# A change to a kernel

A Trainium2 kernel in Tile for eight cores. Each change is traced through the code before it is run; then its result is given, and at the end why.

## The inputs

From the reference program:

~~~python
D_MODEL = 1024
BATCH = 1
SEQ = 1024
DEPTH = 1
HEAD_DIM = 64
Q_BLOCK = 128
EPS = 1e-6
A_HEADS = 8
A_W = A_HEADS * HEAD_DIM
B_HEADS = 8
B_W = B_HEADS * HEAD_DIM
B_Q_RANK = 256
B_KV_RANK = 128
IDX_HEADS = 8
IDX_DIM = 32
IDX_TOPK_MAX = 256
C_GROUPS = ((128, 1), (512, 4), (2048, 16))
C_HEADS_PER_GROUP = 4
C_HEADS = C_HEADS_PER_GROUP * len(C_GROUPS)
C_W = C_HEADS * HEAD_DIM
IN_WIDTHS = (A_W, A_W, A_W, A_HEADS, A_W,
             B_Q_RANK, B_KV_RANK, IDX_DIM, IDX_HEADS, B_W,
             C_W, C_W, C_W, C_W,
             D_MODEL, D_MODEL, D_MODEL)
D_IN = sum(IN_WIDTHS)
kernel_name = "hybrid_fox_dsa_dilated_gated"
F32 = jnp.float32
_drawn_inputs = setup_float32
def setup_float32(seed: int = 0) -> dict:
    key = jax.random.key(0)
    ks = jax.random.split(key, 16)
    nrm = lambda k, shape, fan_in: jax.random.normal(k, shape, F32) * (fan_in ** -0.5)
    return {
        "x": jax.random.normal(ks[0], (BATCH, SEQ, D_MODEL), F32),
        "norm_g": 1.0 + 0.05 * jax.random.normal(ks[1], (DEPTH, D_MODEL), F32),
        "w_in": nrm(ks[2], (DEPTH, D_MODEL, D_IN), D_MODEL),
        "b_forget": 1.0 + 0.5 * jax.random.normal(ks[3], (DEPTH, A_HEADS), F32),
        "g_cq": 1.0 + 0.05 * jax.random.normal(ks[4], (DEPTH, B_Q_RANK), F32),
        "w_uq": nrm(ks[5], (DEPTH, B_Q_RANK, B_W), B_Q_RANK),
        "w_uq_idx": nrm(ks[6], (DEPTH, B_Q_RANK, IDX_HEADS * IDX_DIM), B_Q_RANK),
        "g_ckv": 1.0 + 0.05 * jax.random.normal(ks[7], (DEPTH, B_KV_RANK), F32),
        "w_ukv": nrm(ks[8], (DEPTH, B_KV_RANK, 2 * HEAD_DIM), B_KV_RANK),
        "w_a": nrm(ks[9], (DEPTH, A_W, D_MODEL), A_W),
        "w_b": nrm(ks[10], (DEPTH, B_W, D_MODEL), B_W),
        "w_c": nrm(ks[11], (DEPTH, C_W, D_MODEL), C_W),
        "w_o": nrm(ks[12], (DEPTH, D_MODEL, D_MODEL), D_MODEL),
        "final_g": 1.0 + 0.05 * jax.random.normal(ks[13], (D_MODEL,), F32),
    }
def setup_float32(seed=0):
    import zlib
    import numpy as np
    out = dict(_drawn_inputs(seed))
    spreads = {}
    factors = {'g_ckv': 6.884}
    for name, (base, spread) in spreads.items():
        noise = np.random.default_rng([zlib.crc32(name.encode()), seed]).standard_normal(out[name].shape)
        drawn = base * np.exp(spread * noise) if base else spread * noise
        out[name] = __import__('jax').numpy.asarray(drawn.astype(out[name].dtype))
    for name, factor in factors.items():
        out[name] = (out[name] * factor).astype(out[name].dtype)
    return out
def setup_inputs():
    return {k: jnp.asarray(v).astype(jnp.bfloat16) for k, v in setup_float32(0).items()}
~~~

## The kernel

This version passes the check below. Parts that the changes do not touch are left out, as marked.

~~~python
import numpy as np
import ml_dtypes
from concourse import mybir
import concourse.bass as bass
from contextlib import ExitStack
from concourse.kernels.custom_comms.mesh import tile_mesh_allgather_device
# ... lines 7 to 12 stand in the diff
NEG = -1e30
EPS = 1e-6
G = [list(range(8))]
WIDTHS = (512, 512, 512, 8, 512, 256, 128, 32, 8, 512, 768, 768, 768, 768, 1024, 1024, 1024)
OFF = [0] + np.cumsum(WIDTHS).tolist()
(QA, KA, VA, FA, ZA, CQ, CKV, KIDX, WIDX, ZB, QC, KC, VC, ZC, GA, GB, GC, _) = OFF
def input_shard_spec():
    return {"x": (None, ("core_a", "core_b", "hbm"), None)}
def _tables():
    q = np.arange(128)[:, None]
    slopes = np.exp2(-8.0 * (np.arange(12) + 1.0) / 12)
    diag = np.where(np.arange(128)[None, :] <= q, 0.0, NEG)
    ct = np.zeros((8, 128, 1152))
    dist = 128 + q - np.arange(256)[None, :]
    band = (dist >= 0) & (dist <= 128)
    j = np.arange(128)
    same = (j[:, None] % 2) == (j[None, :] % 2)
    dd = (j[:, None] - j[None, :]) // 2
    for r in range(8):
        t, p = r // 2, r % 2
        first = band & ((np.arange(256)[None, :] >= 128) | (p == 1))
        ct[r, :, 0:256] = np.where(first, -slopes[t] * dist, NEG)
        ct[r, :, 256:512] = np.where(band, -slopes[t] * dist, NEG)
        for qo in range(2):
            for k_o in range(2):
                d1 = 2 * (j[:, None] - j[None, :]) + qo - k_o
                o = 512 + 256 * qo + 128 * k_o
                ct[r, :, o:o + 128] = np.where((d1 >= 0) & (d1 <= 128), -slopes[4 + t] * 4.0 * d1, NEG)
# ... lines 41 to 47 stand in the diff
    kaug[32] = pos % 8
    qaug = np.zeros((33, 8, 128))
    for h in range(8):
        qaug[0, h] = qaug[32, h] = 2.0 ** -(h + 1)
    u8 = np.triu(np.ones((8, 8)), 1)
    b = lambda a: np.ascontiguousarray(a).astype(ml_dtypes.bfloat16)
    f = lambda a: np.ascontiguousarray(a).astype(np.float32)
    return dict(ident=b(np.eye(128)), identf=f(np.eye(128)), diag=b(diag), ct=f(ct), cm=b(cm),
                kaug=b(kaug), qaug=b(qaug.reshape(33, 1024)), u8=f(u8))
def kernel(tc, ins, outs):
    nc = tc.nc
    T = {k: nc.inline_tensor(v, name="tab_" + k) for k, v in _tables().items()}
    x = ins["x"][0]
    w_in = ins["w_in"][0].rearrange("(t p) d -> p t d", p=128)
    out = outs[0]
    pid = nc.sync.partition_id()
    ppid = nc.tensor.partition_id()
    par = ppid % 2
    spar = pid % 2
    th = pid // 2
    with tc.sbuf_pool(name="sb", bufs=1) as sb, \
            tc.sbuf_pool(name="wk", bufs=2) as wk, \
            tc.psum_pool(name="big", bufs=2) as big, \
# ... lines 71 to 77 stand in the diff
                flip[0] ^= 1
                eng = "a" if flip[0] else "v"
            if eng == "a":
                return nc.scalar.copy(o, i)
            return nc.vector.tensor_copy(o, i)
        def bigt():
            return big.tile([128, 1024], F32, name="bigt")
        def smt():
            return smp.tile([128, 512], F32, name="smt")
        def tpt():
            return tpp.tile([128, 8, 128], BF, name="tpt")
        def lgt():
            return wk.tile([128, 1024], F32, name="lg", bufs=3)
        def Pt():
            return wk.tile([128, 1024], BF, name="P", bufs=3)
        def ptt():
            return wk.tile([128, 8, 128], BF, name="pt", bufs=3)
        def weave(*specs):
            live = [[g, n] for g, n in specs]
            while live:
                for e in list(live):
                    for _ in range(e[1]):
                        if next(e[0], "end") == "end":
                            live.remove(e)
                            break
        def run(g):
            for _ in g:
                pass
        nc.scalar.preload_act_table_set("natural_log_exp_and_others")
        hT = sb.tile([128, 1024, 8], BF, name="hT", tag="hT")
        kvg = sb.tile([128, 8, 256], BF, name="kvg")
# ... lines 109 to 112 left out
        cc = es.enter_context(tc.collective(replica_groups=G, shared_outs=[hT[:], kvg[:], gr[:], yar[:], ycr[:]], sems=5))
        sems = list(cc.sems)
        def send(dst, src, whole, ns, **pat):
            sem = sems.pop(0)
            inc = cc.remote_dma_broadcast_einops(dst, src, remote_sem=sem, **pat)
            cc.wait_inc(sem, inc, acquire=[whole[:]], expected_ns=ns)
        xo = sb.tile([128, 1024], BF, name="xo")
        nc.sync.dma_start(out=xo[:], in_=x)
        ident = sb.tile([128, 128], BF, name="ident")
        nc.scalar.dma_start(out=ident[:], in_=T["ident"][:, :])
        gbc = sb.tile([128, 1024], BF, name="gbc", tag="fgb")
        nc.sync.dma_start(out=gbc[:], in_=ins["norm_g"][0].partition_broadcast(128))
        w424 = sb.tile([128, 8, 512], BF, name="w424", tag="w424")
        nc.sync.dma_start(out=w424[:, :, 0:424], in_=w_in[:, :, CQ:ZB])
        cqbc = sb.tile([128, 256], BF, name="cqbc")
        nc.scalar.dma_start(out=cqbc[:], in_=ins["g_cq"][0].partition_broadcast(128))
        ckvbc = sb.tile([128, 128], BF, name="ckvbc")
        nc.scalar.dma_start(out=ckvbc[:], in_=ins["g_ckv"][0].partition_broadcast(128))
# ... lines 131 to 175 stand in the diff
        for e in range(2):
# ... lines 177 to 233 stand in the diff
        nc.sync.dma_start(out=kTb[64:97, :], in_=T["kaug"][:, :])
        yc = sb.tile([128, 8, 102], F32, name="yc")
        nc.gpsimd.memset(yc[:], 0.0)
        c12 = dr.tile([1024, 68], F32, name="c12")
        nc.sync.dma_start(out=c12[:, :].rearrange("(s p) f -> p s f", p=128), in_=yc[:, :, 0:68])
        wa = sb.tile([128, 4, 1024], BF, name="wa", tag="w424")
        nc.sync.dma_start(out=wa[:], in_=ins["w_a"][0].rearrange("(t p) d -> p t d", p=128))
        wc = sb.tile([128, 6, 1024], BF, name="wc")
        nc.sync.dma_start(out=wc[:], in_=ins["w_c"][0].rearrange("(t p) d -> p t d", p=128))
# ... lines 243 to 246 left out
        def aqk_gen():
            for c in range(2):
                ps = smt()
                for k in range(8):
                    nc.tensor.matmul(ps[:], w1[:, k, 0:128], hT[:, 512 * c:512 * c + 512, k], start=(k == 0), stop=(k == 7))
                    if k == 3:
                        yield
                nc.scalar.mul(qTA[0:64, c * 512:(c + 1) * 512], ps[0:64, :], 0.125)
# ... lines 255 to 263 stand in the diff
        t = tpt()
        for i in range(4):
# ... lines 266 to 291 stand in the diff
        fr = sb.tile([128, 8], F32, name="fr")
        def va_gen():
            for r0, n in ((0, 3), (3, 3), (6, 2)):
                ps = smt()
                psv = ps[:, 0:129 * n].rearrange("p (a d) -> p a d", a=n)
                for a in range(n):
                    for k in range(8):
# ... lines 299 to 319 stand in the diff
                nc.tensor.matmul(b[0:64, c * 512:(c + 1) * 512], wukv[:, 0:64], kvg[:, 4 * c:4 * c + 4, 0:128], start=True, stop=True)
            copy(kTb[0:64, :], b[0:64, :], "a")
            ps = smt()
            psv = ps[:].rearrange("p (k d) -> p k d", k=8)
            for k in range(8):
                nc.tensor.matmul(psv[:, k, :], kvg[:, k, 0:128], wukv[:, 64:128], start=True, stop=True)
            copy(vb[:, :, 0:64], psv, "a")
            yield
            ps = smt()
            psv = ps[:].rearrange("p (i q) -> p i q", i=4)
            for i in range(4):
                for k in range(2):
                    nc.tensor.matmul(psv[:, i, :], wuq[:, k, i * 128:(i + 1) * 128], cqT[:, k, :], start=(k == 0), stop=(k == 1))
            qv = qTb[:].rearrange("p (i e) q -> p i e q", e=2)
            nc.scalar.mul(qv[0:64, :, 0, :], psv[0:64, :, :], 0.125)
            nc.scalar.mul(qv[0:64, :, 1, :], psv[64:128, :, :], 0.125)
            yield
        vb = sb.tile([128, 8, 65], BF, name="vb")
        nc.gpsimd.memset(vb[:, :, 64:65], 1.0)
        def forget_gen():
            lf = sb.tile([128, 8], F32, name="lf")
            f1 = sb.tile([128, 8], F32, name="f1")
            nc.vector.tensor_scalar(fr[:], fr[:], bfg[:], None, A.add)
            nc.scalar.activation(f1[:], fr[:], F.Abs)
            nc.scalar.activation(f1[:], f1[:], F.Exp, scale=-1.0)
            nc.scalar.activation(f1[:], f1[:], F.Ln, bias=onet[:])
            nc.vector.scalar_tensor_tensor(lf[:], fr[:], 0.0, f1[:], A.min, A.subtract)
            yield
# ... lines 348 to 352 left out
            nc.vector.tensor_tensor_scan(cs[:], lft[:], lft[:], 0.0, A.add, A.bypass)
            yield
# ... lines 355 to 358 left out
            nc.vector.tensor_scalar(cs[:], cs[:], base[:], -1.0, A.add, A.mult)
            ch = sb.tile([8, 2, 128], BF, name="ch")
            nc.vector.tensor_copy(ch[:, 0, :], cs[:])
            nc.vector.tensor_tensor(ch[:, 1, :], cs[:], ch[:, 0, :], A.subtract)
            nc.gpsimd.dma_start(out=kTA[64:65, :].rearrange("a (b q) -> a b q", b=8), in_=ch[:, 0, :])
            nc.gpsimd.dma_start(out=kTA[96:97, :].rearrange("a (b q) -> a b q", b=8), in_=ch[:, 1, :])
            yield
        gz = sb.tile([128, 8, 608], BF, name="gz")
        def gate_gen():
            for rr in range(8):
                ps = smt()
                for k in range(8):
# ... lines 371 to 378 stand in the diff
                nc.scalar.activation(gz[:, rr, 224:608], ps[:, 0:384], F.Tanh, scale=0.5)
                yield
# ... lines 381 to 404 stand in the diff
            u = sb.tile([128, 1], F32, name="u")
            ju = sb.tile([128, 1024], U16, name="ju")
            nc.vector.memset(cand[:], 32768.0)
            for bit in range(15, -1, -1):
                v = float(1 << bit)
                nc.vector.tensor_scalar(ju[:], sq[:], cand[:], 0.0, A.is_ge, A.add, accum_out=cnt[:])
# ... lines 411 to 418 stand in the diff
        kT0 = sb.tile([64, 640], BF, name="kT0")
        qT1 = sb.tile([64, 512], BF, name="qT1")
        kT1 = sb.tile([64, 512], BF, name="kT1")
        qT2 = sb.tile([64, 512], BF, name="qT2")
        kT2 = sb.tile([64, 512], BF, name="kT2")
        v12 = sb.tile([128, 4, 130], BF, name="v12")
        for c in (64, 129):
            nc.gpsimd.memset(v12[:, :, c:c + 1], 1.0)
        h2 = hT[:].rearrange("p (i m b) k -> p k b m i", m=4, b=2)
        def cproj_gen():
            prev = 896 - par * 512
            ps = smt()
# ... lines 431 to 437 stand in the diff
                nc.tensor.matmul(ps[0:64, 0:128], w1[:, k, 192:256], hT[:, bass.ds(prev, 128), k], start=(k == 0), stop=(k == 7))
            copy(kT0[:, 0:128], ps[0:64, 0:128], "a")
            yield
            for c0, qT, kT in ((256, qT1, kT1), (384, qT2, kT2)):
                ps = smt()
# ... lines 443 to 449 stand in the diff
                psv = ps[:, 0:256].rearrange("p (a d) -> p a d", a=2)
                for a in range(2):
                    for k in range(8):
                        nc.tensor.matmul(psv[:, a, :], h2[:, k, bass.ds(par, 1), a0 + a, :], w1[:, k, 641:769], start=(k == 0), stop=(k == 7))
                copy(v12[:, a0:a0 + 2, :].rearrange("p a (g d) -> p a g d", g=2)[:, :, :, 0:64], psv.rearrange("p a (g d) -> p a g d", g=2), "a")
                yield
        def trans(P, nb, eng):
            t = tpt()
            for i in range(nb):
                nc.tensor.transpose(t[:, i, :], P[:, i * 128:(i + 1) * 128], ident[:])
            pt = ptt()
            copy(pt[:, 0:nb, :], t[:, 0:nb, :], eng)
            return pt
        ya = sb.tile([128, 8, 64], BF, name="ya")
        def aatt_gen():
            rc = sb.tile([128, 8], F32, name="rc")
            nmA = sb.tile([128, 8], F32, name="nmA")
            st = {}
            def second(i):
                st["t", i] = trans(st.pop(i), i + 1, "a" if i % 2 else "v")
            def third(i):
                pt = st.pop(("t", i))
                pv = smt() if i % 4 == 0 else st["pv"]
                st["pv"] = pv
                for kb in range(i + 1):
                    nc.tensor.matmul(pv[:, (i % 4) * 128:(i % 4) * 128 + 65], pt[:, kb, :], vA[:, kb, :], start=(kb == 0), stop=(kb == i))
                if i % 4 == 3:
                    pvv = pv[:].rearrange("p (b d) -> p b d", b=4)
                    i0 = i - 3
                    nc.vector.reciprocal(rc[:, i0:i0 + 4], pvv[:, :, 64])
                    nc.vector.tensor_tensor(ya[:, i0:i0 + 4, :], pvv[:, :, 0:64], rc[:, i0:i0 + 4].unsqueeze(2).broadcast_to([128, 4, 64]), A.mult)
            for i in range(8):
                W = (i + 1) * 128
                b = bigt()
                for c in range(0, W, 512):
                    e = min(W, c + 512)
                    last = e == W
                    nc.tensor.matmul(b[:, c:e], qTA[:, i * 128:(i + 1) * 128], kTA[:, c:e], start=True, stop=not last)
                    if last:
                        nc.tensor.matmul(b[:, W - 128:W], ident[:], diag[:], start=False, stop=True)
                nc.vector.tensor_reduce(nmA[:, i:i + 1], b[:, 0:W], X, A.max, negate=True)
                P = Pt()
                nc.scalar.activation(P[:, 0:W], b[:, 0:W], F.Exp, bias=nmA[:, i:i + 1])
                st[i] = P
                yield
                if i:
                    second(i - 1)
                if i > 1:
                    third(i - 2)
            yield
            second(7)
            third(6)
            yield
            third(7)
            send(yar[:], ya[:], yar, 3000, rearrange="R P S F -> S P R F")
        def catt_gen():
# ... lines 506 to 511 left out
            for i in range(4):
                vb0 = [v0[:, bass.ds(prevb if i == 0 else par * 4 + (i - 1), 1), :], v0[:, bass.ds(par * 4 + i, 1), :]]
                jobs.append((qT0[:, i * 128:(i + 1) * 128], kT0[:, i * 128:i * 128 + 256], 256, 0 if i == 0 else 256, vb0))
# ... lines 515 to 520 left out
            def first(g):
                b = bigt()
                P = Pt()
                lg = lgt()
# ... lines 525 to 531 left out
                for n in range(4):
# ... lines 533 to 535 left out
                    nc.vector.tensor_tensor_reduce(out=lg[:, o:o + W], in0=b[:, o:o + W], in1=ctab[:, tb:tb + W], op0=A.add, op1=A.min, scale=-1.0, scalar=3e38, accum_out=nm[:, c:c + 1])
                    nc.scalar.activation(P[:, o:o + W], lg[:, o:o + W], F.Exp, bias=nm[:, c:c + 1], scale=-1.0)
                return P, pos
            def second(g, P, pos):
                t = tpt()
                s = 0
                for n in range(4):
                    W = jobs[4 * g + n][2]
                    for a in range(W // 128):
                        nc.tensor.transpose(t[:, s, :], P[:, pos[n] + a * 128:pos[n] + (a + 1) * 128], ident[:])
                        s += 1
                pt = ptt()
                copy(pt[:, 0:s, :], t[:, 0:s, :], "a")
# ... lines 549 to 562 left out
            for n, g in enumerate((1, 2, 0)):
                st[g] = first(g)
                yield
                if n:
                    gp = (1, 2, 0)[n - 1]
                    second(gp, *st[gp])
                    if gp == 2:
                        nc.sync.dma_start(out=cv[bass.ds(spar, 1)].rearrange("a i t f -> (a i) t f"), in_=co[:].rearrange("p t g f -> p t (g f)"))
                        nc.sync.dma_start(out=yc[:, :, 34:102], in_=c12[:, :].rearrange("(s p) f -> p s f", p=128))
            yield
            second(0, *st[0])
            nc.sync.dma_start(out=yc[:, bass.ds(spar * 4, 4), 0:34], in_=co0[:])
            send(ycr[:], yc[:], ycr, 4000, rearrange="R P S F -> S P R F")
            yield
        yzb = sb.tile([128, 512], BF, name="yzb")
        ybn = sb.tile([128, 8, 64], BF, name="ybn")
        def batt_gen():
            nmB = sb.tile([128, 8], F32, name="nmB")
            rcB = sb.tile([128, 8], F32, name="rcB")
            st = {}
            def second(h):
                st["t", h] = trans(st.pop(h), 8, "a" if h % 4 else "v")
            def third(h):
                pt = st.pop(("t", h))
                pv = smt() if h % 4 == 0 else st["pv"]
                st["pv"] = pv
                for kb in range(8):
                    nc.tensor.matmul(pv[:, (h % 4) * 128:(h % 4) * 128 + 65], pt[:, kb, :], vb[:, kb, :], start=(kb == 0), stop=(kb == 7))
                if h % 4 == 3:
                    pvv = pv[:].rearrange("p (b d) -> p b d", b=4)
                    h0 = h - 3
                    nc.vector.reciprocal(rcB[:, h0:h0 + 4], pvv[:, :, 64])
                    nc.vector.tensor_tensor(ybn[:, h0:h0 + 4, :], pvv[:, :, 0:64], rcB[:, h0:h0 + 4].unsqueeze(2).broadcast_to([128, 4, 64]), A.mult)
            for h in range(8):
                b = bigt()
                for c in range(2):
                    nc.tensor.matmul(b[:, c * 512:(c + 1) * 512], qTb[:, h, :], kTb[:, c * 512:(c + 1) * 512], start=True, stop=True)
                lg = lgt()
                nc.vector.tensor_tensor_reduce(out=lg[:], in0=b[:], in1=mb[:], op0=A.add, op1=A.min, scale=-1.0, scalar=3e38, accum_out=nmB[:, h:h + 1])
                P = Pt()
                nc.scalar.activation(P[:], lg[:], F.Exp, bias=nmB[:, h:h + 1], scale=-1.0)
                st[h] = P
                yield
                if h:
                    second(h - 1)
                if h > 1:
                    third(h - 2)
            yield
            second(7)
            third(6)
            yield
            third(7)
        yT = sb.tile([128, 14, 128], BF, name="yT")
        macc = sb.tile([128, 1024], F32, name="macc", tag="acc")
        gv = lambda c: gr[:, :, 224 + 128 * c:352 + 128 * c]
        v8 = lambda ap: ap.rearrange("p (a d) -> p a d", a=8)
        def branch(yz, c0, n, wt):
            t = tpt()
            for i in range(n):
                nc.tensor.transpose(t[:, i, :], yz[:, i * 128:(i + 1) * 128], ident[:])
            copy(yT[:, c0:c0 + n, :], t[:, 0:n, :])
            b = bigt()
# ... lines 625 to 630 left out
        def abranch():
            nc.vector.tensor_tensor(yza[:].rearrange("p (s d) -> p s d", s=8), yar[:], gr[:, :, 0:64], A.mult)
            return branch(yza, 0, 4, wa)
        def cbranch():
            fv = ycr[:].rearrange("p (t e) (g f) -> p e g t f", e=2, g=3)
            md = sb.tile([128, 2, 12], F32, name="md")
            for v in range(2):
                nc.vector.tensor_tensor(md[:, v, :].rearrange("p (g t) -> p g t", g=3), fv[:, 0, :, :, 32 + v], fv[:, 1, :, :, 32 + v], A.add)
            ov = ycr[:].rearrange("p (t e) (g f) -> p g e t f", e=2, g=3)
            oc = sb.tile([128, 12, 64], BF, name="oc")
            for g in range(3):
                nc.vector.tensor_tensor(oc[:, 4 * g:4 * g + 4, :], ov[:, g, 0, :, 0:32].bitcast(BF), ov[:, g, 1, :, 0:32].bitcast(BF), A.add)
            nmx = sb.tile([128, 4], F32, name="nmx")
            mgt = md[:, 1, :].rearrange("p (g t) -> p t g", g=3)
            nc.vector.tensor_reduce(nmx[:], mgt, X, A.min)
            ee = sb.tile([128, 12], F32, name="ee")
            eg = ee[:].rearrange("p (g t) -> p g t", g=3)
            nc.vector.tensor_tensor(eg, nmx[:].unsqueeze(1).broadcast_to([128, 3, 4]), md[:, 1, :].rearrange("p (g t) -> p g t", g=3), A.subtract)
            nc.scalar.activation(ee[:], ee[:], F.Exp)
            dd = sb.tile([128, 12], F32, name="dd")
            nc.vector.tensor_tensor(dd[:], ee[:], md[:, 0, :], A.mult)
            ssum = sb.tile([128, 4], F32, name="ssum")
            nc.vector.tensor_reduce(ssum[:], dd[:].rearrange("p (g t) -> p t g", g=3), X, A.add)
            nc.vector.reciprocal(ssum[:], ssum[:])
            nc.vector.tensor_tensor(eg, eg, ssum[:].unsqueeze(1).broadcast_to([128, 3, 4]), A.mult)
            gc_ = lgt()
            nc.vector.tensor_tensor(gc_[:, 0:768].rearrange("p (h d) -> p h d", h=12), oc[:], ee[:].unsqueeze(2).broadcast_to([128, 12, 64]), A.mult)
            nc.vector.tensor_tensor(yzc[:].rearrange("p (r d) -> p r d", r=8), gc_[:, 0:768].rearrange("p (r d) -> p r d", r=8), gr[:, :, 128:224], A.mult)
            b = branch(yzc, 8, 6, wc)
            mt = lgt()
            nc.vector.scalar_tensor_tensor(v8(mt[:]), gv(2), 1.0, v8(b[:]), A.add, A.mult)
            nc.vector.tensor_tensor(macc[:], macc[:], mt[:], A.add)
        gg = gate_gen()
# ... lines 664 to 690 stand in the diff
        cbranch()
        b = abranch()
        mg = sb.tile([128, 1024], BF, name="mg", tag="lo")
        mT = sb.tile([128, 8, 128], BF, name="mT")
        mt = lgt()
        for e in range(2):
            h5 = slice(512 * e, 512 * e + 512)
            v4 = lambda ap: ap.rearrange("p (a d) -> p a d", a=4)
            nc.vector.scalar_tensor_tensor(v4(mt[:, h5]), gv(0)[:, 4 * e:4 * e + 4, :], 1.0, v4(b[:, h5]), A.add, A.mult)
            nc.vector.tensor_tensor(mg[:, h5], macc[:, h5], mt[:, h5], A.add)
            t = tpt()
            for k in range(4):
                nc.tensor.transpose(t[:, k, :], mg[:, (4 * e + k) * 128:(4 * e + k + 1) * 128], ident[:])
            copy(mT[:, 4 * e:4 * e + 4, :], t[:, 0:4, :], "a")
        b = bigt()
# ... lines 706 to 709 left out
        yo = lgt()
        yg = lgt()
        of = sb.tile([128, 1024], BF, name="of", tag="hi")
        junk = wk.tile([128, 1024], BF, name="junk", bufs=1)
        ssf = sb.tile([128, 2], F32, name="ssf")
        rsf = sb.tile([128, 1], F32, name="rsf")
        for e in range(2):
            h5 = slice(512 * e, 512 * e + 512)
            nc.vector.scalar_tensor_tensor(yo[:, h5], b[:, h5], 0.25, xo[:, h5], A.mult, A.add)
            nc.scalar.activation(junk[:, h5], yo[:, h5], F.Square, accum_out=ssf[:, e:e + 1])
            nc.vector.tensor_tensor(yg[:, h5], yo[:, h5], fgb[:, h5], A.mult)
        nc.vector.tensor_tensor(rsf[:], ssf[:, 0:1], ssf[:, 1:2], A.add)
        nc.scalar.activation(rsf[:], rsf[:], F.Ln, bias=epst[:], scale=1.0 / 1024)
        nc.scalar.activation(rsf[:], rsf[:], F.Exp, scale=-0.5)
        nc.vector.tensor_scalar(of[:, 0:512], yg[:, 0:512], rsf[:], None, A.mult)
        nc.scalar.mul(of[:, 512:1024], yg[:, 512:1024], rsf[:])
        es.close()
        og = sb.tile([128, 8, 1024], BF, name="og", tag="w1")
        tile_mesh_allgather_device(tc, og[:], of[:], "R p f -> S p R f", replica_groups=G)
        nc.sync.dma_start(out=out[0].rearrange("(r p) d -> p r d", p=128), in_=og[:])
~~~

## The check

Each version is built for the chip and then run in the instruction-level simulator with its race detector on. The run must end, and the outputs must be finite and agree with the reference within bounds. A version can fail by a data race, a semaphore race, a deadlock, NaN or inf, wrong values, a read of memory that it has not written, or a refusal by the build. The simulator fills memory that was never written with NaN and refuses most reads of bytes that still belong to an earlier tile. Tile gives a tile its slot at its first write; tiles of one tag take their slots in the order in which the code first writes them, while other ready work may be reordered; a deadlock over slots is found when the kernel is built.

## Change 1, to the kernel above

~~~diff
--- before.py
+++ after.py
@@ -7,6 +7,7 @@
 BF = mybir.dt.bfloat16
 F32 = mybir.dt.float32
 U16 = mybir.dt.uint16
+H16 = mybir.dt.float16
 A = mybir.AluOpType
 F = mybir.ActivationFunctionType
 X = mybir.AxisListType.X
@@ -41,7 +42,7 @@
         ct[r, :, 1024:1152] = np.where(same & (dd >= 0), -slopes[8 + t] * 16.0 * dd, NEG)
     cm = np.zeros((8, 128, 1024))
     for r in range(8):
-        cm[r] = np.where(np.arange(1024)[None, :] <= 128 * r + q, 0.0, NEG)
+        cm[r] = np.where(np.arange(1024)[None, :] <= 128 * r + q, 0.0, -1e20)
     kaug = np.zeros((33, 1024))
     pos = np.arange(1024)
     kaug[0] = (pos // 8) * 8
@@ -71,7 +72,7 @@
             tc.psum_pool(name="tp", bufs=2) as tpp, \
             tc.psum_pool(name="sm", bufs=2) as smp, \
             tc.tile_pool(name="dr", bufs=1, space=bass.MemoryType.DRAM) as dr, \
-            tc.manual_schedule(engines={mybir.EngineType.PE, mybir.EngineType.SP}):
+            tc.manual_schedule(engines={mybir.EngineType.PE, mybir.EngineType.SP, mybir.EngineType.Activation, mybir.EngineType.DVE}):
         flip = [0]
         def copy(o, i, eng=None):
             if eng is None:
@@ -131,45 +132,45 @@
         wuqi = sb.tile([128, 2, 256], BF, name="wuqi")
         nc.scalar.dma_start(out=wuqi[:], in_=ins["w_uq_idx"][0].rearrange("(t p) d -> p t d", p=128))
         w1 = sb.tile([128, 8, 1024], BF, name="w1", tag="w1")
-        for o, c in [(QA, 0), (KA, 64), (VA, 512)]:
-            nc.sync.dma_start(out=w1[:, :, c:c + 64], in_=w_in[:, :, bass.ds(pid * 64 + o, 64)])
-        nc.sync.dma_start(out=w1[:, :, 576:577], in_=w_in[:, :, bass.ds(pid + FA, 1)])
+        def w1load(o, c, idx=pid, n=64):
+            nc.sync.dma_start(out=w1[:, :, c:c + n], in_=w_in[:, :, bass.ds(idx * n + o, n)])
+        w1load(QA, 0)
+        w1load(KA, 64)
+        zw = sb.tile([128, 640], BF, name="zw")
+        nc.vector.memset(zw[:], 0.0)
         epst = sb.tile([128, 1], F32, name="epst")
         nc.vector.memset(epst[:], EPS)
         onet = sb.tile([128, 1], F32, name="onet")
         nc.vector.memset(onet[:], 1.0)
-        def rms(src, n, name):
-            junk = wk.tile([128, 1024], BF, name="junk", bufs=1)
-            ss = sb.tile([128, 1], F32, name="ss" + name)
-            rs = sb.tile([128, 1], F32, name="rs" + name)
-            nc.scalar.activation(junk[:, 0:n], src, F.Square, accum_out=ss[:])
-            nc.scalar.activation(ss[:], ss[:], F.Ln, bias=epst[:], scale=1.0 / n)
-            nc.scalar.activation(rs[:], ss[:], F.Exp, scale=-0.5)
-            return rs
-        zw = sb.tile([128, 640], BF, name="zw")
-        nc.vector.memset(zw[:], 0.0)
         def warm(n):
             for _ in range(n):
                 ps = smt()
                 nc.tensor.matmul(ps[:], zw[:, 0:128], zw[:, 128:640], start=True, stop=True)
-        warm(11)
-        rs0 = rms(xo[:], 1024, "x")
+        warm(9)
+        junk = wk.tile([128, 1024], BF, name="junk", bufs=1)
+        ss0 = sb.tile([128, 1], F32, name="ss0")
+        rs0 = sb.tile([128, 1], F32, name="rs0")
+        nc.scalar.activation(junk[:], xo[:], F.Square, accum_out=ss0[:])
+        nc.scalar.activation(ss0[:], ss0[:], F.Ln, bias=epst[:], scale=1.0 / 1024)
+        nc.scalar.activation(rs0[:], ss0[:], F.Exp, scale=-0.5)
+        gx = lgt()
+        nc.vector.tensor_tensor(gx[:], xo[:], gbc[:], A.mult)
         hi = sb.tile([128, 1024], BF, name="hi", tag="hi")
-        nc.vector.scalar_tensor_tensor(hi[:], xo[:], rs0[:], gbc[:], A.mult, A.mult)
+        lo = sb.tile([128, 1024], BF, name="lo", tag="lo")
         hoT = sb.tile([128, 128, 8], BF, name="hoT")
         hov = hoT[:].rearrange("p r k -> p k r")
+        loT = sb.tile([128, 8, 128], BF, name="loT")
+        hs = [slice(0, 512), slice(512, 1024)]
+        for e in range(2):
+            nc.vector.tensor_scalar(hi[:, hs[e]], gx[:, hs[e]], rs0[:], None, A.mult)
         for e in range(2):
             t = tpt()
             for k in range(4):
                 nc.tensor.transpose(t[:, k, :], hi[:, (4 * e + k) * 128:(4 * e + k + 1) * 128], ident[:])
-            hcp = copy(hov[:, 4 * e:4 * e + 4, :], t[:, 0:4, :], "av"[e])
+            nc.scalar.copy(hov[:, 4 * e:4 * e + 4, :], t[:, 0:4, :])
         send(hT[:].rearrange("p (R r) k -> p R (r k)", R=8), hoT[:].rearrange("p r k -> p (r k)"), hT, 8000, repeat="R p f -> S p R f")
-        hf = lgt()
-        with tc.issue_after(hcp.ins):
-            nc.vector.scalar_tensor_tensor(hf[:], xo[:], rs0[:], gbc[:], A.mult, A.mult)
-        lo = sb.tile([128, 1024], BF, name="lo", tag="lo")
-        nc.vector.tensor_tensor(lo[:], hf[:], hi[:], A.subtract)
-        loT = sb.tile([128, 8, 128], BF, name="loT")
+        for e in range(2):
+            nc.vector.scalar_tensor_tensor(lo[:, hs[e]], gx[:, hs[e]], rs0[:], hi[:, hs[e]], A.mult, A.subtract)
         ps = smt()
         for k in range(8):
             nc.tensor.matmul(ps[:, 0:424], hov[:, k, :], w424[:, k, 0:424], start=(k == 0), stop=False)
@@ -177,57 +178,67 @@
             t = tpt()
             for k in range(4):
                 nc.tensor.transpose(t[:, k, :], lo[:, (4 * e + k) * 128:(4 * e + k + 1) * 128], ident[:])
-            copy(loT[:, 4 * e:4 * e + 4, :], t[:, 0:4, :], "av"[e])
+            nc.vector.tensor_copy(loT[:, 4 * e:4 * e + 4, :], t[:, 0:4, :])
         for k in range(8):
             nc.tensor.matmul(ps[:, 0:424], loT[:, k, :], w424[:, k, 0:424], start=False, stop=(k == 7))
         pj = sb.tile([128, 424], F32, name="pj")
         nc.vector.tensor_copy(pj[:], ps[:, 0:424])
-        ko = KIDX - CQ
+        ko, wo = KIDX - CQ, WIDX - CQ
+        ss2 = sb.tile([128, 2], F32, name="ss2")
+        rs2 = sb.tile([128, 2], F32, name="rs2")
+        nc.scalar.activation(junk[:, 0:128], pj[:, 256:384], F.Square, scale=128.0 ** -0.5, accum_out=ss2[:, 0:1])
+        nc.scalar.activation(junk[:, 128:384], pj[:, 0:256], F.Square, scale=1.0 / 16, accum_out=ss2[:, 1:2])
+        nc.scalar.activation(ss2[:], ss2[:], F.Ln, bias=epst[:])
+        nc.scalar.activation(rs2[:], ss2[:], F.Exp, scale=-0.5)
+        sgn = sb.tile([128, 8], F32, name="sgn")
+        nc.scalar.activation(sgn[:], pj[:, wo:wo + 8], F.Sign)
+        absw = sb.tile([128, 8], F32, name="absw")
+        nc.scalar.activation(absw[:], pj[:, wo:wo + 8], F.Abs)
         kst = sb.tile([128, 96], BF, name="kst")
-        rsk = rms(pj[:, 256:384], 128, "k")
         nc.vector.tensor_copy(kst[:, 0:32], pj[:, ko:ko + 32])
         nc.vector.tensor_copy(kst[:, 64:96], pj[:, ko:ko + 32])
         nc.vector.tensor_tensor(kst[:, 32:64], pj[:, ko:ko + 32], kst[:, 0:32], A.subtract)
         ckn = sb.tile([128, 128], BF, name="ckn")
-        nc.vector.scalar_tensor_tensor(ckn[:], pj[:, 256:384], rsk[:], ckvbc[:], A.mult, A.mult)
+        nc.vector.scalar_tensor_tensor(ckn[:], pj[:, 256:384], rs2[:, 0:1], ckvbc[:], A.mult, A.mult)
+        cqn = sb.tile([128, 256], F32, name="cqn")
+        nc.vector.scalar_tensor_tensor(cqn[:], pj[:, 0:256], rs2[:, 1:2], cqbc[:], A.mult, A.mult)
         ag2 = sb.tile([128, 256], BF, name="ag2")
-        nc.gpsimd.memset(ag2[:], 0.0)
+        nc.gpsimd.memset(ag2[96:128, 128:256], 0.0)
         t = tpt()
         nc.tensor.transpose(t[0:96, 1, :], kst[:], ident[:])
         nc.tensor.transpose(t[:, 0, :], ckn[:], ident[:])
-        nc.vector.tensor_copy(ag2[:, 0:128], t[:, 0, :])
-        nc.vector.tensor_copy(ag2[0:96, 128:256], t[0:96, 1, :])
+        nc.scalar.copy(ag2[:, 0:128], t[:, 0, :])
+        nc.scalar.copy(ag2[0:96, 128:256], t[0:96, 1, :])
         send(kvg[:], ag2[:], kvg, 4000, repeat="R p f -> S p R f")
         tick = dr.tile([1, 8], BF, name="tick")
-        nc.sync.dma_start(out=tick[:, :], in_=hoT[0:1, 127:128, :].rearrange("a r k -> a (r k)"))
+        nc.sync.dma_start(out=tick[:, :], in_=ag2[0:1, 128:136])
+        w1load(VA, 512)
+        w1load(FA, 576, n=1)
+        w1load(VC, 577, th)
         cmask = sb.tile([128, 1024], BF, name="cmask")
         nc.sync.dma_start(out=cmask[:], in_=T["cm"][bass.ds(pid, 1), :, :].rearrange("a p d -> (a p) d"))
-        wgt = sb.tile([128, 8, 608], BF, name="wgt", tag="wgt")
-        def wload(o, c, n):
-            nc.sync.dma_start(out=wgt[:, :, c:c + n], in_=w_in[:, :, bass.ds(pid * n + o, n)])
-        wload(ZA, 0, 64)
-        wload(ZB, 64, 64)
-        tick2 = dr.tile([1, 8], BF, name="tick2")
-        nc.sync.dma_start(out=tick2[:, :], in_=ag2[0:1, 128:136])
         bfg = sb.tile([128, 1], BF, name="bfg")
         nc.sync.dma_start(out=bfg[:], in_=ins["b_forget"][0, bass.ds(pid, 1)].partition_broadcast(128))
         u8 = sb.tile([8, 8], F32, name="u8")
         nc.sync.dma_start(out=u8[:], in_=T["u8"][:, :])
         identf = sb.tile([128, 128], F32, name="identf")
         nc.sync.dma_start(out=identf[:], in_=T["identf"][:, :])
-        for o, c, n in [(ZC, 128, 96), (GA, 224, 128), (GB, 352, 128), (GC, 480, 128)]:
-            wload(o, c, n)
+        for g in range(3):
+            w1load(QC + 256 * g, 128 + 128 * g, th)
+            w1load(KC + 256 * g, 192 + 128 * g, th)
+        w1load(VC + 256, 641, th)
+        w1load(VC + 512, 705, th)
         wuq = sb.tile([128, 2, 512], BF, name="wuq")
         nc.sync.dma_start(out=wuq[:], in_=ins["w_uq"][0].rearrange("(t p) d -> p t d", p=128))
         wukv = sb.tile([128, 128], BF, name="wukv")
         nc.sync.dma_start(out=wukv[:], in_=ins["w_ukv"][0])
-        for g in range(3):
-            for o, c in [(QC, 128 + 128 * g), (KC, 192 + 128 * g), (VC, 577 + 64 * g)]:
-                nc.sync.dma_start(out=w1[:, :, c:c + 64], in_=w_in[:, :, bass.ds(th * 64 + (o + 256 * g), 64)])
+        wgt = sb.tile([128, 8, 608], BF, name="wgt", tag="wgt")
+        for o, c, n in [(ZA, 0, 64), (ZB, 64, 64), (ZC, 128, 96), (GA, 224, 128), (GB, 352, 128), (GC, 480, 128)]:
+            nc.sync.dma_start(out=wgt[:, :, c:c + n], in_=w_in[:, :, bass.ds(pid * n + o, n)])
+        ctab = sb.tile([128, 1152], F32, name="ctab")
+        nc.sync.dma_start(out=ctab[:], in_=T["ct"][bass.ds(pid, 1), :, :].rearrange("a p d -> (a p) d"))
         diag = sb.tile([128, 128], BF, name="diag")
         nc.sync.dma_start(out=diag[:], in_=T["diag"][:, :])
-        ctab = sb.tile([128, 1152], F32, name="ctab")
-        nc.sync.dma_start(out=ctab[:], in_=T["ct"][bass.ds(pid, 1), :, :].rearrange("a p d -> (a p) d"))
         qTb = sb.tile([97, 8, 128], BF, name="qTb")
         kTb = sb.tile([97, 1024], BF, name="kTb")
         nc.sync.dma_start(out=qTb[64:97, :, :].rearrange("p h q -> p (h q)"), in_=T["qaug"][:, :])
@@ -255,9 +266,6 @@
                 copy(kTA[0:64, c * 512:(c + 1) * 512], ps[64:128, :], "a")
                 yield
         aq = aqk_gen()
-        rsc = rms(pj[:, 0:256], 256, "c")
-        cqn = sb.tile([128, 256], F32, name="cqn")
-        nc.vector.scalar_tensor_tensor(cqn[:], pj[:, 0:256], rsc[:], cqbc[:], A.mult, A.mult)
         cqh = sb.tile([128, 2, 256], BF, name="cqh")
         nc.vector.tensor_copy(cqh[:, 0, :], cqn[:])
         nc.vector.tensor_tensor(cqh[:, 1, :], cqn[:], cqh[:, 0, :], A.subtract)
@@ -266,26 +274,28 @@
             nc.tensor.transpose(t[:, i, :], cqh[:, i // 2, (i % 2) * 128:(i % 2) * 128 + 128], ident[:])
         cqT = sb.tile([128, 4, 128], BF, name="cqT")
         nc.vector.tensor_copy(cqT[:], t[:, 0:4, :])
-        next(aq)
         ps = smt()
         for i in range(4):
             nc.tensor.matmul(ps[:, 0:256], cqT[:, i, :], wuqi[:, i % 2, :], start=(i == 0), stop=(i == 3))
         next(aq)
         qst = sb.tile([128, 8, 96], BF, name="qst")
         psv = ps[:, 0:256].rearrange("p (h d) -> p h d", h=8)
-        nc.scalar.copy(qst[:, :, 0:32], psv)
-        nc.vector.tensor_copy(qst[:, :, 32:64], psv)
-        nc.vector.tensor_tensor(qst[:, :, 64:96], psv, qst[:, :, 32:64], A.subtract)
+        nc.vector.tensor_copy(qst[:, :, 0:32], psv)
+        nc.vector.tensor_tensor(qst[:, :, 64:96], psv, qst[:, :, 0:32], A.subtract)
+        nc.scalar.copy(qst[:, :, 32:64], qst[:, :, 0:32])
+        wmx = sb.tile([128, 2], F32, name="wmx")
+        nc.vector.tensor_reduce(wmx[:, 0:1], absw[:], X, A.max)
+        nc.vector.tensor_reduce(wmx[:, 1:2], qst[:, :, 0:32], mybir.AxisListType.XY, A.max, apply_absolute_value=True)
+        nc.vector.tensor_scalar(wmx[:], wmx[:], 1e-15, None, A.max)
+        nc.vector.reciprocal(wmx[:], wmx[:])
+        nc.vector.tensor_scalar(absw[:], absw[:], wmx[:, 0:1], wmx[:, 1:2], A.mult, A.mult)
         t = tpt()
         for h in range(8):
             nc.tensor.transpose(t[0:96, h, :], qst[:, h, :], ident[:])
         qsT = sb.tile([96, 8, 128], BF, name="qsT")
         nc.vector.tensor_copy(qsT[:], t[0:96, :, :])
-        wo = WIDX - CQ
-        absw = sb.tile([128, 8], F32, name="absw")
-        sgn = sb.tile([128, 8], F32, name="sgn")
-        nc.scalar.activation(absw[:], pj[:, wo:wo + 8], F.Abs)
-        nc.scalar.activation(sgn[:], pj[:, wo:wo + 8], F.Sign)
+        dg = sb.tile([128, 8, 128], H16, name="dg")
+        nc.vector.tensor_tensor(dg[:], ident[:].unsqueeze(1).broadcast_to([128, 8, 128]), sgn[:].unsqueeze(2).broadcast_to([128, 8, 128]), A.mult)
         nat = sb.tile([128, 8, 130], BF, name="nat")
         vA = nat[:, :, 0:65]
         v0 = nat[:, :, 65:130]
@@ -299,21 +309,36 @@
                         nc.tensor.matmul(psv[:, a, :], hT[:, (r0 + a) * 128:(r0 + a + 1) * 128, k], w1[:, k, 512:641], start=(k == 0), stop=(k == 7))
                     if a < n - 1:
                         yield
-                nc.vector.tensor_copy(fr[:, r0:r0 + n], psv[:, :, 64])
+                nc.scalar.copy(fr[:, r0:r0 + n], psv[:, :, 64])
                 copy(nat[:, r0:r0 + n, 0:129], psv, "a")
                 yield
             for c in (64, 129):
                 nc.gpsimd.memset(nat[:, :, c:c + 1], 1.0)
-        acc = sb.tile([128, 1024], F32, name="acc", tag="acc")
+        acc = bigt()
+        val = sb.tile([128, 1024], BF, name="val")
         def score_gen():
+            prev = None
+            def add(h, r):
+                for c in range(2):
+                    nc.tensor.matmul(acc[:, hs[c]], dg[:, h, :], r[:, hs[c]], start=False, stop=(h == 7))
             for h in range(8):
-                b = bigt()
+                r = wk.tile([128, 1024], H16, name="rl", tag="P", bufs=3)
                 for c in range(2):
-                    nc.tensor.matmul(b[:, c * 512:(c + 1) * 512], qsT[:, h, :], kvg[0:96, 4 * c:4 * c + 4, 128:256], start=True, stop=True)
-                r = lgt()
-                nc.scalar.activation(r[:], b[:], F.Relu, scale=absw[:, h:h + 1])
-                nc.vector.scalar_tensor_tensor(acc[:], r[:], sgn[:, h:h + 1], (cmask if h == 0 else acc)[:], A.mult, A.add)
-                yield
+                    b = tpp.tile([128, 512], F32, name="sct", tag="tpt")
+                    nc.tensor.matmul(b[:], qsT[:, h, :], kvg[0:96, 4 * c:4 * c + 4, 128:256], start=True, stop=True)
+                    if c:
+                        nc.vector.tensor_scalar(r[:, hs[c]], b[:], 0.0, absw[:, h:h + 1], A.max, A.mult)
+                    else:
+                        nc.scalar.activation(r[:, hs[c]], b[:], F.Relu, scale=absw[:, h:h + 1])
+                yield
+                if h == 0:
+                    for c in range(2):
+                        nc.tensor.matmul(acc[:, hs[c]], ident[:], cmask[:, hs[c]], start=True, stop=False)
+                    nc.vector.tensor_scalar(val[:], cmask[:], -1.0, None, A.is_ge)
+                else:
+                    add(h - 1, prev)
+                prev = r
+            add(7, prev)
         def bkv_gen():
             b = bigt()
             for c in range(2):
@@ -371,8 +396,8 @@
                     nc.tensor.matmul(ps[:, 0:224], hT[:, rr * 128:(rr + 1) * 128, k], wgt[:, k, 0:224], start=(k == 0), stop=(k == 7))
                 tz = wk.tile([128, 224], F32, name="tz")
                 nc.scalar.activation(tz[:], ps[:, 0:224], F.Tanh, scale=0.5)
+                yield
                 nc.vector.scalar_tensor_tensor(gz[:, rr, 0:224], tz[:], 1.0, ps[:, 0:224], A.add, A.mult)
-                yield
                 ps = smt()
                 for k in range(8):
                     nc.tensor.matmul(ps[:, 0:384], hT[:, rr * 128:(rr + 1) * 128, k], wgt[:, k, 224:608], start=(k == 0), stop=(k == 7))
@@ -381,24 +406,19 @@
             send(gr[:], gz[:], gr, 6000, rearrange="R P S F -> S P R F")
         mb = sb.tile([128, 1024], BF, name="mb")
         def topk_gen():
-            val = sb.tile([128, 1024], BF, name="val")
-            nc.vector.tensor_scalar(val[:], cmask[:], -1.0, None, A.is_ge)
             mx = sb.tile([128, 1], F32, name="mx")
             mn = sb.tile([128, 1], F32, name="mn")
+            rg = sb.tile([128, 1], F32, name="rg")
+            qb = sb.tile([128, 1], F32, name="qb")
+            sq = sb.tile([128, 1024], U16, name="sq")
             nc.vector.tensor_reduce(mx[:], acc[:], X, A.max)
             jf = lgt()
             nc.vector.tensor_tensor_reduce(out=jf[:], in0=acc[:], in1=val[:], op0=A.mult, op1=A.max, scale=-1.0, scalar=-3e38, accum_out=mn[:])
-            yield
-            rg = sb.tile([128, 1], F32, name="rg")
-            nc.vector.tensor_scalar(rg[:], mx[:], mn[:], 1e-20, A.add, A.add)
+            nc.vector.tensor_scalar(rg[:], mx[:], 0.0, mn[:], A.max, A.add)
+            nc.vector.tensor_scalar(rg[:], rg[:], 1.0 / 65532, 1e-17, A.mult, A.max)
             nc.vector.reciprocal(rg[:], rg[:])
-            nc.vector.tensor_scalar(rg[:], rg[:], 65533.0, None, A.mult)
-            lb = sb.tile([128, 1], F32, name="lb")
-            nc.vector.tensor_scalar(lb[:], mn[:], -1.0, None, A.mult)
-            q1 = lgt()
-            nc.vector.tensor_scalar(q1[:], acc[:], lb[:], lb[:], A.max, A.subtract)
-            sq = sb.tile([128, 1024], U16, name="sq")
-            nc.vector.scalar_tensor_tensor(sq[:], q1[:], rg[:], val[:], A.mult, A.add)
+            nc.vector.tensor_scalar(qb[:], mn[:], rg[:], 1.25, A.mult, A.add)
+            nc.scalar.activation(sq[:], acc[:], F.Relu, bias=qb[:], scale=rg[:])
             yield
             cand = sb.tile([128, 1], F32, name="cand")
             cnt = sb.tile([128, 1], F32, name="cnt")
@@ -411,8 +431,7 @@
                 nc.vector.tensor_scalar(u[:], cnt[:], 255.5, v, A.is_ge, A.mult)
                 nxt = float(1 << (bit - 1)) if bit else 0.0
                 nc.vector.scalar_tensor_tensor(cand[:], u[:], nxt - v, cand[:], A.add, A.add)
-                if bit % 2 == 0:
-                    yield
+                yield
             nc.vector.tensor_scalar(cand[:], cand[:], 1.0, None, A.max)
             nc.vector.tensor_scalar(mb[:], sq[:], cand[:], NEG, A.is_lt, A.mult)
         qT0 = sb.tile([64, 512], BF, name="qT0")
@@ -431,7 +450,7 @@
             for k in range(8):
                 nc.tensor.matmul(ps[:], w1[:, k, 128:256], hT[:, bass.ds(par * 512, 512), k], start=(k == 0), stop=(k == 7))
             nc.scalar.mul(qT0[:], ps[0:64, :], 0.125)
-            copy(kT0[:, 128:640], ps[64:128, :], "v")
+            copy(kT0[:, 128:640], ps[64:128, :], "a")
             yield
             ps = smt()
             for k in range(8):
@@ -443,7 +462,7 @@
                 for k in range(8):
                     nc.tensor.matmul(ps[:], w1[:, k, c0:c0 + 128], h2[:, k, bass.ds(par, 1), :, :], start=(k == 0), stop=(k == 7))
                 nc.scalar.mul(qT[:], ps[0:64, :], 0.125)
-                copy(kT[:], ps[64:128, :], "v")
+                copy(kT[:], ps[64:128, :], "a")
                 yield
             for a0 in (0, 2):
                 ps = smt()
@@ -664,27 +683,29 @@
         fg = forget_gen()
         va = va_gen()
         sg = score_gen()
+        cp = cproj_gen()
+        bk = bkv_gen()
         for h in range(8):
             next(sg)
             if next(aq, 1) is not None:
                 next(va, None)
+        run(sg)
         run(va)
-        next(fg)
-        next(gg)
-        next(fg)
-        next(gg)
-        next(fg)
-        run(bkv_gen())
-        weave((topk_gen(), 1), (gg, 1))
+        tk = topk_gen()
+        next(tk)
+        for g in (fg, cp, fg, cp, fg, cp, cp, cp, cp, bk, bk, bk):
+            next(g, None)
+            next(tk, None)
+        weave((tk, 1), (gg, 1))
         wb = sb.tile([128, 4, 1024], BF, name="wb", tag="wgt")
         nc.sync.dma_start(out=wb[:], in_=ins["w_b"][0].rearrange("(t p) d -> p t d", p=128))
-        nc.scalar.preload_act_table_set("natural_log_exp_and_others")
-        weave((batt_gen(), 1), (cproj_gen(), 1))
         wos = sb.tile([128, 8, 1024], BF, name="wos", tag="hT")
         nc.sync.dma_start(out=wos[:], in_=ins["w_o"][0].rearrange("(t p) d -> p t d", p=128))
         fgb = sb.tile([128, 1024], BF, name="fgb", tag="fgb")
         nc.sync.dma_start(out=fgb[:], in_=ins["final_g"][:].partition_broadcast(128))
-        weave((catt_gen(), 1), (aatt_gen(), 1))
+        nc.scalar.preload_act_table_set("natural_log_exp_and_others")
+        weave((batt_gen(), 1), (catt_gen(), 1))
+        weave((aatt_gen(), 1))
         nc.vector.tensor_tensor(yzb[:].rearrange("p (s d) -> p s d", s=8), ybn[:], gr[:, :, 64:128], A.mult)
         b = branch(yzb, 4, 4, wb)
         nc.vector.scalar_tensor_tensor(v8(macc[:]), gv(1), 1.0, v8(b[:]), A.add, A.mult)
~~~

### Trace

1. The hunks in order.
 - `H16` is float16. `cm` masks with -1e20 instead of -1e30. Manual order now covers Activation and DVE too.
 - `w1load` re-orders the `w1` loads. `rms` is inlined, `gx` takes an `lg` slot, and `hi`/`lo` are made in halves.
 - `ss2`/`rs2` join two norms. `ag2` has a smaller memset. `tick` reads `ag2`, and `wgt` loads later.
 - `next(aq)` is called once. `qst` copies change, and `wmx` rescales `absw`. `dg` [128,8,128] fp16 is new.
 - `acc` moves to PSUM (`bigt`). `rl` shares tag "P", and `sct` shares tag "tpt".
 - The gate `yield` moves. The top-k scaling is rewritten with `sq` on ScalarE. Two `kT` copies go to ScalarE.
 - The driver re-orders `cproj`, `bkv`, `forget` and top-k, and weaves `batt` with `catt`, then `aatt` alone.

2. Are all `w1` columns loaded where they were? `bass.ds(idx * n + o, n)` with n=64 gives `pid*64+o`, and with n=1 gives `pid+FA`. Columns: 0, 64, 512, 576, 577, then 128/192, 256/320, 384/448, then 641 and 705. Together they cover 0 to 768, the last column that `w1[:, k, 641:769]` reads.

3. Norms. `Square` with scale 128^-0.5 sums to the mean over 128, and with 1/16 to the mean over 256; `Ln` with `epst` and `Exp` at -0.5 follow. Column 0 goes to `ckn`, column 1 to `cqn`. `hi` rounds `gx*rs0`, and `lo` subtracts that same `hi`, so the split holds.

4. Is any byte of `ag2` unwritten? The copies write `[:, 0:128]` and `[0:96, 128:256]`; the memset writes `[96:128, 128:256]`. The three cover [128,256]. `tick` reads row 0, columns 128 to 135, which the second copy wrote. Its inputs come from DMAs issued before it on SP or on ScalarE, so SP does not wait on itself.

5. PSUM. `big` is 2 tiles of 4 KiB = 4 banks, `tp` 2, `sm` 2: 8 in all. `sct` is 512 fp32 = 2 KiB, one bank, as `tpt` is. `acc` holds one `big` slot until its last read, and `bkv_gen` uses the other. All `acc` reads (`mx`, `jf`, `sq`) stand before the first yield of `topk_gen`, ahead of `bk`.

6. Accumulation. Trip h=0 writes `r` and yields. The second `next` issues `ident` x `cmask` with `start=True` per bank, writes `val`, then makes the scores of h=1. Trip 1 resumes with `add(0, r0)`. After eight `next`, `run(sg)` issues `add(6)` and `add(7)`, which stops. The Trainium skill's PSUM page says a first matmul clears the bits of its own bank only; each 512-column half owns its bank and has one start. No other group opens there.

7. Can fp16 overflow? `absw` becomes at most 1/max|q|, so a relu score is at most the sum of 32 |k| terms, some tens; the limit is 65504. The scale is one positive number per query row, so the order within a row survives. Products of `dg` (0 or ±1) are exact; the loss is one rounding of `r`, 2^-11 relative. With about 1024 scores per row, near-ties within roughly 3e-4 of the spread touch about a tenth of the late rows. That can swap a borderline key; `g_ckv` at 6.884 makes branch B sensitive, but few keys move. This stays open as a small risk.

8. Top-k arithmetic. Masked columns: -1e20 x 0 in `jf` gives zero, so `mn` >= 0. `rg` is (max(mx,0)+mn)/65532, at least 1e-17, so its reciprocal is at most 1e17 and -1e20 x 1e17 = -1e37 is finite; Relu gives 0. The lowest valid value maps to 1.25, the highest to 65533.25, below 65535. `cand` is at least 1, so masked columns fall under `is_lt`. No inf appears.

9. Operands. `tensor_scalar` on `absw` has two fp32 pointers; on `b` an immediate and a pointer. `jf` has one PSUM input. `wmx[:, 1:2]` reduces the 8x32 dims to one column. GpSimd memsets only SBUF. All fit their engines.

10. Generator counts. `aqk` yields 4 times: one early `next`, three in the loop, so `va` advances from h=3 and `run(va)` finishes it. The tuple has `cp` 6 times for 6 yields, `fg` 3 for the 3 printed yields, `bk` 3 for 2 yields. All their work is traced before `gg` and attention. `weave((aatt_gen(), 1))` passes one pair, which unpacks properly.

11. `smt` held across yields: the index `ps` and the half-done `aq` tile are two, with no third before `qst` reads the first. In the gate the `ps` read moves past a yield, but only `tk` runs between, and it takes no `smt`.

12. Does in-order ScalarE deadlock on tag "P" (3 slots) with `batt` and `catt`? First writes run B0, C1, B1, C2, B2, C0. C2 needs B0, whose transposes are traced after C2's `Exp`. They are on PE, after the C2 matmuls, which need the `big` slot of C1, freed by DVE reductions. PE therefore transposes B0, whose reads end, and C2's `Exp` runs. The copy for h=0 is on DVE, not behind that `Exp`.

13. Next trips: B2 waits for C1, transposed on PE after B2's matmul, which needs bB1, freed by DVE. C0 waits for B1 likewise, and B3 for C2, B4 for C0. `lg` C2 reuses B0's slot after its `Exp`. `pt` holds two of `batt` and one of `catt`, 3 slots. `batt` holds one `pv`; lines 549 to 562 of `catt` are left out, so its own use cannot be counted. No cycle appears in printed lines.

14. `wos` takes `hT`'s slot: `cproj`, `va`, `aqk` and `gg` are all traced before. `fgb` follows `gbc`'s last read in `gx`. `macc` alone now has tag "acc". Sends pop five semaphores, one each, in one order on all cores.

15. Forecast: no fault is certain. The riskiest new access is `acc` in PSUM, closed by one start per bank and by its reads ending before `bk`; the remainders are fp16 ties and the hidden `catt` lines. It should pass.

Verdict before the run: it passes the check (chance of passing: 76 in 100).

### Result

The version passed the check.

## Why change 1 passed

A near version produced NaN or inf:

~~~text
concourse.bass_interp.WorkerFailure: Worker process crashed during simulation: 1 (exit code 1)
Worker 1 raised bass_rust.NonfiniteError: dt.float32@bigt_352_set:[[1024, 128], [1, 1024]]_scaled_and_biased has 1023 nonfinite elements, 0.780487060546875%
~~~

From that version to this one:

~~~diff
--- before.py
+++ after.py
@@ -43,5 +43,5 @@
     cm = np.zeros((8, 128, 1024))
     for r in range(8):
-        cm[r] = np.where(np.arange(1024)[None, :] <= 128 * r + q, 0.0, NEG)
+        cm[r] = np.where(np.arange(1024)[None, :] <= 128 * r + q, 0.0, -1e20)
     kaug = np.zeros((33, 1024))
     pos = np.arange(1024)
@@ -415,8 +415,8 @@
             jf = lgt()
             nc.vector.tensor_tensor_reduce(out=jf[:], in0=acc[:], in1=val[:], op0=A.mult, op1=A.max, scale=-1.0, scalar=-3e38, accum_out=mn[:])
-            nc.vector.tensor_scalar(rg[:], mx[:], mn[:], 1e-20, A.add, A.add)
+            nc.vector.tensor_scalar(rg[:], mx[:], 0.0, mn[:], A.max, A.add)
+            nc.vector.tensor_scalar(rg[:], rg[:], 1.0 / 65532, 1e-17, A.mult, A.max)
             nc.vector.reciprocal(rg[:], rg[:])
-            nc.vector.tensor_scalar(rg[:], rg[:], 65533.0, None, A.mult)
-            nc.vector.tensor_scalar(qb[:], mn[:], rg[:], 1.0, A.mult, A.add)
+            nc.vector.tensor_scalar(qb[:], mn[:], rg[:], 1.25, A.mult, A.add)
             nc.scalar.activation(sq[:], acc[:], F.Relu, bias=qb[:], scale=rg[:])
             yield
~~~

The easiest place to break was the affine that ScalarE applies before Relu: `nc.scalar.activation(sq[:], acc[:], F.Relu, bias=qb[:], scale=rg[:])`, where `acc` includes the mask. The near version's message fits that intermediate: a `bigt` tile in fp32, "scaled_and_biased", with the access pattern `[[1024, 128], [1, 1024]]` (128 rows of 1024 values) and 1023 nonfinite elements.

The differing lines explain it. There the mask was `NEG`, -1e30, and the only floor on the range was 1e-20, so `rg` could reach 65533/1e-20, about 6.6e24. A product of -1e30 and anything above about 3.4e8 leaves fp32. 1023 elements fit the row of query 0 on the first core: one valid key, 1023 masked. With a score of zero or below there, `mx` and `mn` cancel, the floor alone remains, and the scale is huge (likely; the message prints neither the row nor which core worker 1 ran).

Here `A.max` with 0.0 stops that cancellation, the floor `1e-17` caps the reciprocal at 1e17, and the mask is -1e20, so the product is at worst -1e37, which is finite and which Relu turns to 0. In every row with a masked key `qb` stays between 1.25 and about 65533. The fp32 limit is arithmetic; the nonfinite check comes from the message.

On a chip. No chip run of this version is shown, and a pass in the simulator leaves that open.

The trace in hindsight. The forecast was right. Step 8 decided it: it computed 1e17, -1e37 and the cap of 65533.25, which come from the lines that separate this version from the near one. Its endpoints are bounds, not exact images: `mn` is held at zero by the masked columns and `mx` by `A.max`, so a row whose valid scores are all positive has its lowest above 1.25, and one whose scores are all negative has its highest below 65533.25. Its `mn` >= 0 also does not follow for query 1023, which has no masked column. Neither slip can produce an inf. Step 15 still named `acc` in PSUM as the riskiest access, although the scaled mask was the tighter place.

Step 11 holds: in `weave((tk, 1), (gg, 1))` only `tk` runs between the gate's steps while it lives, and once it ends nothing does. It ends first, since 13 of its 17 yields are taken before the weave (one by the first `next(tk)`, 12 by the tuple) and the gate still has 16.

Step 7's estimate of a tenth of the late rows is a guess; the pass settles the doubt within the check's bounds. Step 13 is wrong in "B4 for C0": with three slots in the order B0, C1, B1, C2, B2, C0, B3, B4, the slot B4 takes is B2's, whose transposes are traced just before B4, and C0's goes to B5. Step 13 also rested on the left-out `catt` lines; the build found no deadlock.

To carry over. When a masked score tensor is rescaled by a data-dependent reciprocal, multiply the mask constant by the largest reciprocal that the floor permits, including a row with a single valid key, and check that the product stays inside fp32.
